# A change to a kernel

A Trainium2 kernel in Tile. Each change is traced through the code before it is run; then its result is given, and at the end why.

## The inputs

From the reference program:

~~~python
D_MODEL = 1024
BATCH = 1
SEQ = 256
DEPTH = 2
GRID_W = 64
CTX_LEN = 256
D_MIX = D_MODEL
NA_HEADS = 8
NA_HEAD_DIM = 64
NA_WIDTH = NA_HEADS * NA_HEAD_DIM
NA_KR = 8
NA_KC = 16
DN_HEAD_DIM = 128
DN_WIDTH = D_MIX - NA_WIDTH
DN_HEADS = DN_WIDTH // DN_HEAD_DIM
DN_CONV = 5
DN_CHUNK = 64
ROPE_THETA = 10000.0
D_FF_DENSE = 2816
N_EXPERTS = 8
TOP_K = 2
D_FF_EXPERT = 3584
N_DENSE = (DEPTH + 1) // 2
N_MOE = DEPTH // 2
DEEPNORM_ALPHA = (2.0 * DEPTH) ** 0.25
DEEPNORM_BETA = (8.0 * DEPTH) ** -0.25
P_IN = 3 * NA_WIDTH + 4 * DN_WIDTH + 4 * DN_HEADS
LN_EPS = 1e-5
RMS_EPS = 1e-6
kernel_name = 'hybrid_natten_gdn_moe_diffusion_block'
_drawn_inputs = setup_inputs
def setup_inputs(seed: int = 0) -> dict:
    key = jax.random.key(seed)
    ks = jax.random.split(key, 32)
    f32 = jnp.float32
    D = D_MODEL
    def nrm(k, shape, s):
        return jax.random.normal(k, shape, f32) * s
    dt = jnp.exp(jax.random.uniform(ks[9], (DEPTH, 2, DN_HEADS), f32, math.log(1e-3), math.log(1e-1)))
    return {
        'x': nrm(ks[0], (BATCH, SEQ, D), 1.0),
        'c': nrm(ks[1], (BATCH, D), 1.0),
        'ctx': nrm(ks[2], (BATCH, CTX_LEN, D), 1.0),
        'c_ctx': nrm(ks[3], (D,), 1.0),
        'w_mod': nrm(ks[4], (DEPTH, D, 6 * D), 0.5 * D ** -0.5),
        'b_mod': nrm(ks[5], (DEPTH, 6 * D), 0.02),
        'w_in': nrm(ks[6], (DEPTH, D, P_IN), D ** -0.5),
        'dn_conv_w': nrm(ks[7], (DEPTH, DN_CONV, 3 * DN_WIDTH), DN_CONV ** -0.5),
        'dn_a_log': jnp.log(jax.random.uniform(ks[8], (DEPTH, 2, DN_HEADS), f32, 1.0, 16.0)),
        'dn_dt_bias': dt + jnp.log(-jnp.expm1(-dt)),
        'dn_norm_g': 1.0 + nrm(ks[10], (DEPTH, DN_HEAD_DIM), 0.02),
        'na_rpb': nrm(ks[11], (DEPTH, NA_HEADS, 2 * NA_KR - 1, 2 * NA_KC - 1), 0.1),
        'na_out_g': 1.0 + nrm(ks[12], (DEPTH, NA_WIDTH), 0.02),
        'w_out': nrm(ks[13], (DEPTH, D_MIX, D), DEEPNORM_BETA * D_MIX ** -0.5),
        'ln1_g': 1.0 + nrm(ks[14], (DEPTH, D), 0.02),
        'ln1_b': nrm(ks[15], (DEPTH, D), 0.02),
        'ln2_g': 1.0 + nrm(ks[16], (DEPTH, D), 0.02),
        'ln2_b': nrm(ks[17], (DEPTH, D), 0.02),
        'ffn_w_gate': nrm(ks[18], (N_DENSE, D, D_FF_DENSE), D ** -0.5),
        'ffn_w_up': nrm(ks[19], (N_DENSE, D, D_FF_DENSE), D ** -0.5),
        'ffn_w_down': nrm(ks[20], (N_DENSE, D_FF_DENSE, D), DEEPNORM_BETA * D_FF_DENSE ** -0.5),
        'moe_router': nrm(ks[21], (N_MOE, D, N_EXPERTS), D ** -0.5),
        'moe_w_gate': nrm(ks[22], (N_MOE, N_EXPERTS, D, D_FF_EXPERT), D ** -0.5),
        'moe_w_up': nrm(ks[23], (N_MOE, N_EXPERTS, D, D_FF_EXPERT), D ** -0.5),
        'moe_w_down': nrm(ks[24], (N_MOE, N_EXPERTS, D_FF_EXPERT, D), DEEPNORM_BETA * D_FF_EXPERT ** -0.5),
    }
def setup_inputs(seed=0):
    import zlib
    import numpy as np
    out = dict(_drawn_inputs(seed))
    spreads = {}
    factors = {'b_mod': 3.564, 'dn_a_log': 4.161, 'dn_norm_g': 44.786, 'na_rpb': 8.0, 'na_out_g': 26.511}
    for name, (base, spread) in spreads.items():
        noise = np.random.default_rng([zlib.crc32(name.encode()), seed]).standard_normal(out[name].shape)
        drawn = base * np.exp(spread * noise) if base else spread * noise
        out[name] = __import__('jax').numpy.asarray(drawn.astype(out[name].dtype))
    for name, factor in factors.items():
        out[name] = (out[name] * factor).astype(out[name].dtype)
    return out
~~~

## The kernel

This version passes the check below. Parts that the changes do not touch are left out, as marked.

~~~python
import math
from contextlib import ExitStack
import numpy as np
import concourse.bass as bass
import concourse.tile as tile
from concourse import bacc, mybir
F32 = mybir.dt.float32
F32R = mybir.dt.float32r
I32 = mybir.dt.int32
AF = mybir.ActivationFunctionType
ALU = mybir.AluOpType
AX = mybir.AxisListType
PSUM = bass.MemoryType.PSUM
DRAM = bass.MemoryType.DRAM
P = 128
D = 1024
KD = D // P
# ... lines 18 to 20 left out
NE = 8
ALPHA = 4.0 ** 0.25
# ... lines 23 to 25 left out
def run(*gens):
    gens = list(gens)
    while gens:
        gens = [g for g in gens if next(g, gens) is None]
TURNS = ((0, 0, 7), (3, 0, 7), (1, 0, 4), (4, 0, 7), (1, 4, 7), (5, 0, 7), (2, 0, 4), (6, 0, 7), (2, 4, 7), (7, 0, 7))
ALL = tuple(getattr(mybir.EngineType, n) for n in ("PE", "DVE", "Activation", "Pool", "SP"))
NS = 13
STEPS = (32, 64, 128, 160, 192)
# ... lines 34 to 40 stand in the diff
    def __init__(self, tc, I, out):
# ... lines 42 to 47 stand in the diff
        ]
    def pool(self, stack, name, bufs=1, side=None, space=None):
        kw = dict(name=name, bufs=bufs, reuse_waits="tile")
        if side:
            kw["side"] = side
        if space is not None:
# ... lines 54 to 60 stand in the diff
        self.mm(ps, al, bh, start=False, stop=stop)
    def split(self, hi, lo, src, eng=None, both=False):
        eng.tensor_copy(hi, src) if both else self.nc.scalar.copy(hi, src)
        (eng or self.nc.vector).tensor_tensor(lo, src, hi.bitcast(F32), ALU.subtract)
    def load(self, src):
        if self.early:
            return self.early.pop(0)
        self.nload += 1
        t = self.slots[self.nload % len(self.slots)] if self.slots else self.raw.tile([P, 2048], F32, name="raw", tag="raw")
        self.nc.sync.dma_start(t[:, 0 : src.shape[-1]], src)
        return t
    def wsplit(self, r, w=2048, eng=(None, None), both=False):
        for j in range((w + 1023) // 1024):
            n = min(1024, w - 1024 * j)
            self.nws += 1
            t = self.wslots[self.nws % 4] if self.wslots else self.wsp.tile([P, 2, 1024], F32R, name="ws", tag="ws")
            self.split(t[:, 0, 0:n], t[:, 1, 0:n], r[:, j * 1024 : j * 1024 + n], eng[j], both)
            yield t[:, 0], t[:, 1]
    def big(self, shape=(P, 512), dt=F32, name="big"):
        return self.pb.tile(list(shape), dt, name=name, tag="b")
    def s2(self, shape, dt=F32, name="s2"):
        return self.pt.tile(list(shape), dt, name=name, tag="t")
# ... lines 83 to 88 left out
    def pst(self, tag, shape=(P, 512), name="ps"):
        if tag == "tp" and self.tp is not None:
            return self.tp[:, 0 : math.prod(shape[1:])].rearrange("p (a b) -> p a b", b=shape[-1]) if len(shape) > 2 else self.tp[:, 0 : shape[1]]
        if tag == "e":
            self.ne += 1
            tag = ("acc", "acc", "m")[self.ne % 3]
        kw = dict(bufs=dict(m=1, g=3).get(tag, 2))
        return self.ps.tile(list(shape), F32, name=name, tag=tag, **kw)
    def run(self):
        nc, tc, I = self.nc, self.tc, self.I
        with ExitStack() as top:
            self.const = c = self.pool(top, "const")
            self.dram = top.enter_context(tc.tile_pool(name="scr", bufs=1, space=DRAM))
# ... lines 102 to 107 left out
            early = self.pool(pre, "early")
# ... lines 109 to 133 left out
            self.x1_d = self.dram.tile([4, P, D], F32, name="x1d")
            self.x2_d = self.dram.tile([4, P, D], F32, name="x2d")
            self.mod_queue = [(0, n) for n in range(4, 12)] + [(1, n) for n in range(12)]
            with pre:
# ... lines 138 to 143 left out
                X = self.xtiles()
                xt = [[self.big(name="xt") for _ in range(2)] for i in range(4)]
                nc.gpsimd.dma_start(self.rope, I["rope"])
                steps = [self.xpose_mod(*self.mod_cols(0, 0, w), w, xt[2 * w : 2 * w + 2], X) for w in range(2)]
# ... lines 148 to 160 left out
                x1, ab = self.mixer(1, X, tail, top)
# ... lines 162 to 198 left out
        for _ in range(n):
# ... lines 200 to 228 left out
    def mixer(self, l, X, tail, keep=None):
        nc, tc, I = self.nc, self.tc, self.I
        last = l == 1
        NT = 2 if last else 4
        with ExitStack() as mx:
            C = self.pool(mx, f"c{l}")
# ... lines 235 to 238 left out
            gain = C.tile([P, 2, 4], F32, name="gain")
# ... lines 240 to 263 left out
            def head(kind, h, hl, acc=None):
# ... lines 265 to 277 left out
                tp = self.pst("tp", (P, 4, P), name="ctp")
# ... lines 279 to 298 left out
                xr = x[:, 0:2].rearrange("p i (f w c) -> p (i f) w c", f=2, w=2)
                tr = t1.rearrange("p i (f w c) -> p (i f) w c", f=2, w=2)
# ... lines 301 to 384 left out
            NP = [four(4, f"NP{d}") for d in range(2)]
# ... lines 386 to 438 left out
            na, odn, sz, done = [], {}, {}, {0: False, 1: False, "q": False}
# ... lines 440 to 475 left out
            F = stream()
# ... lines 477 to 527 left out
            def doubling(i, d):
                Y = NP[d][i]
# ... lines 530 to 572 left out
            if last:
                x1 = self.pool(keep, "x1", side="right").tile([P, 2, D], F32, name="x1")
                na = [self.big(name="na") for _ in range(NT)]
            else:
                late = self.pool(mx, "late")
                na = [late.tile([P, 512], F32, name=f"na{i}") for i in range(NT)]
            fill(plan["pre"])
            S, V = {}, {}
# ... lines 581 to 628 left out
    def recur(self, sq, st, d, kT, k_d, v_d, YD, beta, ex, S, V):
# ... lines 630 to 657 left out
        if not end:
            sp = self.pst("g", (P, 4, P), name="sp")
# ... lines 660 to 742 left out
    def attention(self, l, heads, tl, qaT, kaT, VA, na):
        nc = self.nc
        for h in heads:
# ... lines 746 to 750 left out
            for i in tl:
# ... lines 752 to 754 left out
                sp = self.pst("acc", name="sps")[:, 0:w]
# ... lines 756 to 767 left out
                tp = self.pst("tp", (P, 4, P), name="ptp")
# ... lines 769 to 780 left out
    def merged(self, k0, src, gain, ms):
        nc = self.nc
        for k in range(4):
            m2 = self.big((P, 2, 256), F32R, name="m2")
            mh, ml = m2[:, 0], m2[:, 1]
            tp = self.pst("tp", (P, 256), name="mtp")
# ... lines 787 to 831 left out
        yield from self.merged(4, [flat(t) for t in o], gain, ms)
    def row(self, l, c, w, alloc):
        ts = []
        for hf in range(2):
# ... lines 836 to 843 left out
    def merge_out(self, l, w, ms, xs, gr, tags=("acc", "g")):
        st = [self.st.tile([P, 2, 6], F32, name="bst", tag="bst") for i in range(2)]
        tok = lambda i, k: [t[:, i * P : (i + 1) * P] for t in ms[k]]
        for hf in range(2):
# ... lines 848 to 862 left out
    def merge_out_last(self, l, ms, xs, gr, x1):
        nc = self.nc
        st = [self.st.tile([P, 2, 6], F32, name="bst", tag="bst") for i in range(2)]
        tok = lambda i, k: [t[:, i * P : (i + 1) * P] for t in ms[k]]
        ws = [[], []]
        def weights(hf):
            for q in range(2):
                r = self.load(self.I["w_out"][l, hf, q])
                for kk in range(4):
                    ws[hf].append([self.big(dt=F32R, name="wo") for _ in range(2)])
                    self.split(*ws[hf][-1], r[:, 512 * kk : 512 * kk + 512])
# ... lines 874 to 876 left out
        for hf in range(2):
# ... lines 878 to 913 left out
    def ln_rows(self, l, which):
        gb = []
# ... lines 916 to 921 left out
    def norm_mod(self, l, which, w, xs, lm, ch, X, dst):
        nc = self.nc
        sc, sh = self.mod_of_norm(l, which, lm, ch, w)
        ts = xs[0:2]
# ... lines 926 to 931 left out
        gb = self.ln_rows(l, which)
# ... lines 933 to 939 left out
    def ffn(self, X, tail):
        nc, I = self.nc, self.I
        m = self.mods[0]
        for half in range(2):
            H = []
            for f in range(11):
# ... lines 946 to 949 left out
                    H.append([tile(f"H{b}") for b in "hl"])
# ... lines 951 to 953 left out
                def up(acc, hl, cs):
# ... lines 955 to 970 left out
                sg = self.s2([P, 512], name="sg")
# ... lines 972 to 980 left out
            for w in (None,) if half == 0 else (1, 0):
                tl = range(4) if w is None else (2 * w, 2 * w + 1)
                if w is not None:
                    st = [self.st.tile([P, 2, 6], F32, name="bst", tag="bst") for i in range(2)]
                    steps = self.norm_mod(0, 1, w, [xs[i] for i in tl] + [st], 1, 0, X2, self.x2_d if w == 0 else None)
                for hf in range(2):
                    tags = (("acc", "acc", "tp", "tp"), ("g", "g", "g", "tp"))[hf] if w is None else ("acc", "g")[hf : hf + 1] * 2
                    acc = [self.pst(t, name="dacc") for t in tags]
                    for sl in range(3):
                        wd = 2048 if sl < 2 else 1536
                        r = self.load(I["w_dn"][half, hf, :, 2048 * sl : 2048 * sl + wd])
                        for j, (wh, wl) in enumerate(self.wsplit(r, wd)):
                            for q in range(min(2, wd // 512 - 2 * j)):
                                k = 4 * sl + 2 * j + q
                                s = slice(512 * q, 512 * q + 512)
                                for a, i in zip(acc, tl):
# ... lines 997 to 1000 left out
                    for n, (a, i) in enumerate(zip(acc, tl)):
                        self.residual(xs[i][hf], a, gr[i // 2][hf], 1.0 if half else ALPHA, st[n][:, hf] if half else None)
                if w == 1:
                    self.mod_next(12)
                    run(steps)
        return X2, steps
    def moe(self, x1, ab):
        nc, tc, I = self.nc, self.tc, self.I
        v = nc.vector
        with ExitStack() as st:
            F = self.pool(st, "e")
            F2 = self.pool(st, "e2", bufs=2)
            raw2 = [self.pool(st, f"raw{j}") for j in range(3, NS)]
            wsp2 = self.pool(st, "wsp2", bufs=2)
            rt = F.tile([P, KD, NE], F32, name="rt")
            nc.sync.dma_start(rt, I["router"])
            cons = F.tile([P, NE + 6, NE], F32, name="cons")
            nc.sync.dma_start(cons, I["cons"])
            before = cons[:, 0:NE]
            iota = F.tile([P, 640], F32, name="iota")
            nc.sync.dma_start(iota, I["iota"])
            r = [p.tile([P, 2048], F32, name="raw", tag="raw") for p in [self.raw] * 3 + raw2]
            self.slots = [r[3], r[-1], r[-2], r[1], r[2], r[0], *r[-3:3:-1]]
# ... lines 1024 to 1030 stand in the diff
            xe = F.tile([P, 2, KD, P], F32R, name="xe", tag="x")
            xe = [xe[:, j] for j in range(2)]
            ht = F.tile([P, 2, D], F32, name="ht")
            gyd = self.dram.tile([P, 2, 512], F32, name="gyd")
            lpT = self.pst("e", (NE, 256), name="lpT")
            lgT = F.tile([NE, 256], F32, name="lgT")
            lp = self.pst("e", (P, 2, NE), name="lp")
            lg = F.tile([P, 2, NE], F32, name="lg")
            for i in range(2):
                with tc.high_priority(offset=0 if i else tc.cur_priority - self.mark):
                    tok = slice(i * P, (i + 1) * P)
                    for hf in range(2):
                        pt = self.pst("tp", (P, 4, P), name="xps")
                        for c in range(4):
                            nc.tensor.transpose(pt[:, c], x1[:, i, 512 * hf + c * P : 512 * hf + (c + 1) * P], self.ident)
                        for c in range(4):
                            k = 4 * hf + c
                            a, b = ab[0][:, k : k + 1], ab[1][:, k : k + 1]
                            if i == 0 or c % 2:
                                nc.scalar.activation(hT[:, k, tok], pt[:, c], AF.Identity, scale=a, bias=b)
                            else:
                                v.tensor_scalar(hT[:, k, tok], pt[:, c], a, b, ALU.mult, ALU.add)
                    for k in range(KD):
                        self.mm(lpT[:, tok], rt[:, k], hT[:, k, tok], start=k == 0, stop=k == KD - 1)
                    v.tensor_copy(lgT[:, tok], lpT[:, tok])
                    nc.tensor.transpose(lp[:, i], lgT[:, tok], self.ident[0:NE, 0:NE])
                    for hf in range(2):
                        pt = self.pst("tp", name="xps")
                        for c in range(4):
                            nc.tensor.transpose(pt[:, c * P : (c + 1) * P], hT[:, 4 * hf + c, tok], self.ident)
# ... lines 1061 to 1067 left out
            V = F.tile([P, 8, NE], F32, name="V")
            pos, sel, gate = (V[:, 2 * j : 2 * j + 2] for j in (1, 2, 3))
# ... lines 1070 to 1085 left out
            steps = cons[:, NE + 2, 0:NV].unsqueeze(1)
            above = F.tile([P, NE, NV], F32, name="above")
            full = [P, NE, NV]
            v.tensor_tensor(above, steps.broadcast_to(full), V[:, 0].unsqueeze(2).broadcast_to(full), ALU.is_lt)
            over = F.tile([P, 2, NV], F32, name="over")
            v.tensor_reduce(over[:, 1].unsqueeze(2), above[:, 1:NE].rearrange("p e s -> p s e"), AX.X, ALU.add)
# ... lines 1092 to 1096 left out
            self.which = [0] * len(TURNS)
            base = np.cumsum([0] + [6 * (n1 - n0) for _, n0, n1 in TURNS]).tolist()
            pos = [pos, None]
            def places(e, oh, part=0):
                for i in range(2):
                    pe, se = pos[part][:, i, e : e + 1], sel[:, i, e : e + 1]
                    v.tensor_scalar(oh[:, i], iota[:, 0:P], pe, se, ALU.is_equal, ALU.mult)
            def pick(e, part=0, oh=None):
                if oh is None:
                    oh = F2.tile([P, 2, P], F32, name="oh", tag="oh", bufs=1)
                    places(e, oh, part)
                for q in range(4):
                    gp = self.pst("e", (P, 2, P), name="gp")
                    for c in range(2):
                        k = 2 * q + c
                        for i in range(2):
                            self.mm(gp[:, c], ht[:, i, k * P : (k + 1) * P], oh[:, i], start=i == 0, stop=i == 1)
                    self.split(*(t[:, 2 * q : 2 * q + 2] for t in xe), gp)
# ... lines 1115 to 1138 stand in the diff
            for hf in range(2):
                nc.gpsimd.dma_start(gyd[:, hf], gy[hf])
            v.tensor_reduce(sm[:, :, 0:1], lg, AX.X, ALU.max)
            v.tensor_tensor(gate, lg, sm[:, :, 0:1].broadcast_to([P, 2, NE]), ALU.subtract)
# ... lines 1143 to 1149 stand in the diff
            v.tensor_tensor(gate, gate, sm[:, :, 2:3].broadcast_to([P, 2, NE]), ALU.mult)
            key = F.tile([P, NE], F32, name="key")
            rank = F.tile([P, NE], F32, name="rank")
            turn = F.tile([P, NE, NE], F32, name="turn")
            t5 = F2.tile([P, NE, NE], F32, name="t5", tag="sr")
            v.tensor_tensor(key, V[:, 0], cons[:, NE], ALU.add)
            kj = key.unsqueeze(1).broadcast_to([P, NE, NE])
            ke = key.unsqueeze(2).broadcast_to([P, NE, NE])
# ... lines 1158 to 1161 left out
            v.tensor_reduce(rank, turn, AX.X, ALU.add)
            rj = rank.unsqueeze(1).broadcast_to([P, NE, NE])
            v.tensor_tensor(turn, rj, cons[:, NE + 1].unsqueeze(2).broadcast_to([P, NE, NE]), ALU.is_equal)
            v.tensor_copy(V[:, 1], cons[:, NE + 1])
            t6 = F2.tile([P, 8, NE, NE], F32, name="t6", tag="sg")
            ordered = F.tile([P, 8, NE], F32, name="ordered")
            full = [P, 8, NE, NE]
            v.tensor_tensor(t6, V.unsqueeze(2).broadcast_to(full), turn.unsqueeze(1).broadcast_to(full), ALU.mult)
            v.tensor_reduce(ordered, t6, AX.X, ALU.add)
            later = F.tile([P, 2, NE], F32, name="later")
            v.tensor_scalar(later, ordered[:, 2:4], -float(P), None, ALU.add)
            numbers = F.tile([P, 2, NE], I32, name="numbers")
            ways = F.tile([P, 2, NE], F32, name="ways")
            full = [P, NE, NV]
            v.tensor_tensor(above, steps.broadcast_to(full), ordered[:, 0].unsqueeze(2).broadcast_to(full), ALU.is_lt)
            v.tensor_reduce(ways[:, 0], above, AX.X, ALU.add)
            v.tensor_tensor(ways[:, 1], ways[:, 0], cons[:, NE + 3], ALU.not_equal)
            v.tensor_copy(numbers[:, 1], ordered[:, 1])
# ... lines 1180 to 1192 stand in the diff
                    pe, se = pos[:, i, e : e + 1], sel[:, i, e : e + 1]
                    v.tensor_scalar(oh[:, i, 0:rem], iota[:, 0:rem], pe, se, ALU.is_equal, ALU.mult)
                gp = self.pst("e", (P, KD, rem), name="gp")
                for k in range(KD):
                    for i in range(2):
                        self.mm(gp[:, k], ht[:, i, k * P : (k + 1) * P], oh[:, i, 0:rem], start=i == 0, stop=i == 1)
                nc.scalar.copy(xr, gp)
            def any_routing():
# ... lines 1201 to 1206 stand in the diff
                places(TURNS[1][0], ohs[0])
                for t, (e, n0, n1) in enumerate(TURNS):
                    if t + 1 < len(TURNS):
                        e1 = TURNS[t + 1][0]
                        self.which[t + 1] = nc.values_load(
                            numbers[0:1, 1, e1 : e1 + 1], engines=[mybir.EngineType.SP], min_val=0, max_val=NE - 1
                        )
                    ear = ([self.slots[(base[t] + i + 1) % NS] for i in range(min(NS, base[t + 1] - base[t]))], [] if t else split)
                    def ahead(w, t=t):
                        if w and t + 1 < len(TURNS):
                            self.load_ahead(t + 1)
                    def again(w):
                        if w:
                            self.nload = base[t]
# ... lines 1221 to 1223 left out
                    def few(b0, rem, ear=ear, ahead=ahead, back=lambda: None, part=0):
                        self.nload = base[t] + len(ear[0])
                        self.expert(t, ear, b0, rem, F2, xe, Y, ogT, ahead, back, sel, pos[part:], iota, some)
                    def go(w):
                        if w < NV:
# ... lines 1229 to 1235 stand in the diff
                        with tc.If(way == ways[0], preferred_fallthrough_block=False) as cmp:
                            go(ways[0])
                        with cmp.Else():
                            others(ways[1:])
                    with tc.If(way != ORDER[e][0], preferred_fallthrough_block=True, label=f"turn{t}" if t else None) as cmp:
                        others(ORDER[e][1:])
                    with cmp.Else():
                        go(ORDER[e][0])
                    if t + 1 < len(TURNS):
                        now = self.st.tile([P, 2], I32, name="now", tag="now")
                        v.scalar_tensor_tensor(now, ogT[:, 0, 0:2].bitcast(F32), 0.0, ways[:, :, e1], ALU.mult, ALU.add)
                        way = nc.values_load(now[0:1, 0:1], min_val=0, max_val=NV)
# ... lines 1248 to 1257 stand in the diff
                yf, self.tp = (self.pst("tp", name=n) for n in ("yf", "tp"))
                which = [None]
                for e in range(1, NE):
                    which.append(
                        nc.values_load(numbers[0:1, 1, e : e + 1], engines=[mybir.EngineType.SP], min_val=0, max_val=NE - 1)
                    )
                def tokens(e, tag):
                    b0, rem = WAYS[USUAL[e]]
                    if e and b0:
                        pick(e)
                    xr = F2.tile([P, KD, rem], F32, name="xr", tag="xr" + tag, bufs=1) if rem else None
# ... lines 1269 to 1331 stand in the diff
                    nc.gpsimd.tensor_tensor(mv[:, 1:2], mv[:, 1:2], self.mhalf[:, 0:1], ALU.pow)
                    for hf, t in enumerate(ts):
                        v.scalar_tensor_tensor(t, t, mv[:, 0:1], gb[:, hf], ALU.subtract, ALU.mult)
                    for hf, t in enumerate(ts):
                        v.scalar_tensor_tensor(t, t, mv[:, 1:2], gb[:, 2 + hf], ALU.mult, ALU.add)
# ... lines 1337 to 1341 left out
    def source(self, name, t, *at):
        a = self.I[name]
        if not t:
            return a[(TURNS[0][0], *at)]
        return a[(bass.ds(self.which[t], 1), *at)].rearrange("o p c -> (o p) c")
    def load_ahead(self, t):
        _, n0, n1 = TURNS[t]
        src = []
        for n in range(n0, n1 + 1):
            src += [("m_gu", t, n, w, h) for h, w in np.ndindex(2, 2)] if n < n1 else []
            src += [("m_dn", t, 2 * (n - 1) + j) for j in range(2)] if n > n0 else []
        return [self.load(self.source(*a)) for a in src[:NS]]
    def parts(self, src, split, done):
# ... lines 1355 to 1365 stand in the diff
                down(hid, 4 * (n - 1) + 2 * j2 + j, part)
    def expert_chunks(self, t, early, gateup, act, down, spread, ahead, back, split=True):
        self.early, done = list(early[0]), list(early[1])
        self.nws = 0
        _, n0, n1 = TURNS[t]
        at = lambda name, *at: self.source(name, t, *at)
        hid = None
        for n in range(n0, n1 + 1):
# ... lines 1374 to 1384 stand in the diff
                self.way_down(at, n, down, hid, split, done)
            hid = nxt
        ahead(1)
    def expert(self, t, early, b0, rem, F2, xe, Y, ogT, ahead, back, sel, pos, iota, some):
        e, n0, n1 = TURNS[t]
        xr = None
        if rem:
            xr = F2.tile([P, KD, rem], F32, name="xr", tag="xrm", bufs=1)
            if b0:
                some(e, rem, pos[1], xr)
            else:
                self.nc.vector.tensor_add(xr, *(t.bitcast(F32)[:, :, 0:rem] for t in xe))
        gateup, act, down, spread = self.expert_parts(e, n0, n1, b0, rem, F2, xe, xr, Y, ogT, sel, pos, iota, "m")
        self.expert_chunks(t, early, gateup, act, down, spread, ahead, back, split=b0 > 0)
    def expert_parts(self, e, n0, n1, b0, rem, F2, xe, xr, Y, ogT, sel, pos, iota, tag):
        nc = self.nc
        nr = 3 if rem else 1
        o0 = int(tag == "f")
        def spread():
            if tag == "m" and (not rem or not b0):
                nc.gpsimd.memset((ogT[:, 1:3] if b0 else ogT[:, 0]).bitcast(F32), 0.0)
            og = F2.tile([P, 3, 2, P], F32, name="og", tag="og", bufs=1)
            for i in range(2):
                pe, se = pos[0][:, i, e : e + 1], sel[:, i, e : e + 1]
                if b0:
                    nc.vector.tensor_scalar(og[:, 0, i], iota[:, 0:P], pe, se, ALU.is_equal, ALU.mult)
                for r in range(1, nr):
# ... lines 1412 to 1422 stand in the diff
            first, last = k == 0, k == n - 1
            if rem == 32:
                g, first, last = g + 2 * (k % 2), k < 2, k >= n - 2
            self.mm(out[g * rem : (g + 1) * rem], x, w, start=first, stop=last, tile_position=(0, g * rem))
        def gateup(k0, parts):
            if k0 == 0:
                for w in range(0 if b0 else 2, 3 if rem else 2):
                    acc[w] = self.pst("e", name="ga")
            for w, (r, hl) in enumerate(parts if b0 else ()):
                for q in range(2):
                    k, s = k0 + q, slice(512 * q, 512 * q + 512)
                    x = [t[:, k] for t in xe]
                    self.mm3(acc[w], *x, hl[0][:, s], hl[1][:, s], k == 0, k == KD - 1)
            if rem:
                wait.append((k0, parts))
                if not b0 or k0 % 4:
                    for k0, parts in wait:
                        for q in range(2):
                            for w, (r, hl) in enumerate(parts):
# ... lines 1442 to 1458 stand in the diff
                if rem == 64:
                    nc.scalar.activation(sr[up], acc[2][0:64], AF.Silu)
                    nc.vector.tensor_tensor(sr[up], sr[up], acc[2][up], ALU.mult)
                else:
                    both = F2.tile([64, 512], F32, name="both", tag="sg")
                    nc.scalar.copy(both, acc[2][64:128])
# ... lines 1465 to 1476 stand in the diff
            for j in range(2 if b0 else 0):
                c = slice(512 * j, 512 * j + 512)
                h = [t[:, k % 4] for t in hid[0:2]]
# ... lines 1480 to 1486 stand in the diff
                    held.clear()
        return gateup, act, down, spread
def rope_tables():
    t = np.arange(256)
    inv = (10000.0 ** (-np.arange(32, dtype=np.float32) / np.float32(32))).astype(np.float32)
    cos, sin = np.zeros((256, 128), np.float32), np.zeros((256, 128), np.float32)
    for f, pos in enumerate((t // 64, t % 64)):
        ang = pos.astype(np.float32)[:, None] * inv
        cf, sf = np.cos(ang).astype(np.float32), np.sin(ang).astype(np.float32)
# ... lines 1496 to 1499 left out
    r = np.stack([cos, sin]).reshape(2, 2, P, 128)
    return np.ascontiguousarray(r.transpose(2, 0, 1, 3))
def layout(i):
    ca = np.ascontiguousarray
    a = {}
    j = np.arange(P)
    tri = lambda m: m.astype(np.float32)
    lo = j[:, None] <= j[None, :]
    hi = j[:, None] >= j[None, :]
    a["cst"] = ca(np.stack([np.eye(P, dtype=np.float32), tri(lo), tri(hi), tri(~lo), tri(~hi)], 1))
    a["sel"] = ca(np.stack([tri(j % 32 == 0), tri(j % 32 == 1)], 1))
    a["rope"] = rope_tables()
    cc = np.stack([i["c"].reshape(-1), i["c_ctx"].reshape(-1)])
# ... lines 1513 to 1548 left out
    steps = np.array([*STEPS, 999, 999, 999])
# ... lines 1550 to 1574 left out
~~~

## The check

Each version is built for the chip and then run in the instruction-level simulator with its race detector on. The run must end, and the outputs must be finite and agree with the reference within bounds. A version can fail by a data race, a semaphore race, a deadlock, NaN or inf, wrong values, a read of memory that it has not written, or a refusal by the build. The simulator fills memory that was never written with NaN and refuses most reads of bytes that still belong to an earlier tile. Tile gives a tile its slot at its first write; tiles of one tag take their slots in the order in which the code first writes them, while other ready work may be reordered; a deadlock over slots is found when the kernel is built.

## Change 1, to the kernel above

~~~diff
--- before.py
+++ after.py
@@ -34,7 +34,7 @@
 NV = len(STEPS)
 USUAL = (2, 4, 3, 1, 1, 0, 0, 0)
 MANY, FEW = (0, 1, 2), (3, 4, 5, 6, 7)
-LEAD = 10
+LEAD, TAIL = 16, 12
 ORDER = ((2, 0, 3, 4, 5, 1), (4, 0, 1, 2, 5, 3), (3, 0, 1, 2, 5, 4), (1, 2, 3, 4, 0), (1, 2, 0), *[(0, 2, 1)] * 3)
 WAYS = ((0, 32), (0, 64), (P, 0), (P, 32), (P, 64))
 class Kern:
@@ -42,6 +42,7 @@
         self.tc, self.nc, self.I, self.out = tc, tc.nc, I, out
         self.nload, self.nws, self.ne = 0, 0, 0
         self.early, self.slots, self.wslots, self.first, self.tp = [], [], [], None, None
+        self.in_order = False
         self.plan = [
             dict(k=[0, 0, 1, 0], tri=[1, 0, 1, 0], sub=[2, 2, 1, 2, 2, 2, 3, 2], pre=0, per=1.75),
             dict(k=[0, 0, 1, 1], tri=[1, 1, 0, 0], sub=[1, 1, 0, 1, 0, 0, 0, 0], pre=2, per=1.3),
@@ -54,7 +55,12 @@
             kw = dict(name=name, bufs=bufs, space=space)
         return stack.enter_context(self.tc.tile_pool(**kw))
     def mm(self, *a, **k):
-        self.nc.tensor.matmul(*a, **k)
+        self.next(self.nc.tensor.matmul(*a, **k))
+    def tr(self, *a):
+        self.next(self.nc.tensor.transpose(*a))
+    def next(self, ins):
+        if self.in_order:
+            self.tc.keep_in_program_order(ins)
     def mm3(self, ps, ah, al, bh, bl, start, stop):
         self.mm(ps, ah, bl, start=start, stop=False)
         self.mm(ps, ah, bh, start=False, stop=False)
@@ -1024,7 +1030,8 @@
             self.wslots = [p.tile([P, 2, 1024], F32R, name="ws", tag="ws") for p in [self.wsp] * 2 + [wsp2] * 2]
             self.nload, self.nws = 0, 0
             early = self.load_ahead(0)
-            gb = [[F2.tile([P, 512], F32, name="gb", tag=t) for hf in range(2)] for t in ("hh", "hl")]
+            gb = [F2.tile([P, 512], F32, name="gb", tag=t, bufs=1) for t in ("yh", "og", "xrm", "xrf")]
+            gb = [gb[0:2], gb[2:4]]
             for j, hf in np.ndindex(2, 2):
                 nc.sync.dma_start(gb[j][hf], I["ln"][j, 1:2, 512 * hf : 512 * hf + 512].broadcast_to([P, 512]))
             hT = F.tile([P, KD, 256], F32, name="hT", tag="x")
@@ -1115,24 +1122,30 @@
             Y = [self.pst("g", name=f"y{j}") for j in range(3)]
             ogT = F.tile([P, 3, 256], F32R, name="ogT")
             ogF = F.tile([P, 2, 256], F32R, name="ogF")
-            def put_back(e, Y=Y, ogT=ogT, js=(2, 0, 1)):
+            def put_back(e, Y=Y, ogT=ogT, js=(2, 0, 1), room=None, gain=None):
                 ye, o0 = {}, int(0 not in js)
                 for j, tl, th in ((2, "sr", "og"), (0, "sg", "sr"), (1, "sg", "yh")):
                     if j not in js:
                         continue
                     yl = F2.tile([P, 512], F32R, name="yl", tag=tl)
                     yh = F2.tile([P, 512], F32R, name="yh", tag=th, bufs=2 if th == "sr" else 1)
-                    self.split(yh, yl, Y[j])
+                    y = Y[j]
+                    if gain is not None:
+                        y = F2.tile([P, 512], F32, name="yg", tag="yh", bufs=1)
+                        v.tensor_tensor(y, Y[j], gain, ALU.mult)
+                    self.split(yh, yl, y)
                     ye[j] = yh, yl
-                for i in range(2):
-                    tok = slice(i * P, i * P + P)
-                    for hf in range(2):
-                        sp = self.pst("tp", name="sp")
-                        parts = [(o, y) for o, j in ((1 + hf, 2), (0, hf)) if j in js for y in ye[j]]
-                        for n, (o, y) in enumerate(parts):
-                            self.mm(sp, ogT[:, o - o0, tok], y, start=n == 0, stop=n == len(parts) - 1)
-                        ya = x1[:, i, 512 * hf : 512 * hf + 512]
-                        v.scalar_tensor_tensor(ya, sp, gate[:, i, e : e + 1], ya, ALU.mult, ALU.add)
+                def piece(i, hf):
+                    sp = room[2 * i + hf] if room else self.pst("tp", name="sp")
+                    parts = [(o, y) for o, j in ((1 + hf, 2), (0, hf)) if j in js for y in ye[j]]
+                    for n, (o, y) in enumerate(parts):
+                        self.mm(sp, ogT[:, o - o0, i * P : i * P + P], y, start=n == 0, stop=n == len(parts) - 1)
+                    ya = x1[:, i, 512 * hf : 512 * hf + 512]
+                    v.scalar_tensor_tensor(ya, sp, gate[:, i, e : e + 1], ya, ALU.mult, ALU.add)
+                return [lambda i=i, hf=hf: piece(i, hf) for i, hf in np.ndindex(2, 2)]
+            def all_of(steps):
+                for step in steps:
+                    step()
             pick(0)
             gy = [F2.tile([P, 512], F32, name="gy", tag="sg") for hf in range(2)]
             self.row(1, 40, 0, lambda hf: gy[hf])
@@ -1143,7 +1156,7 @@
             nc.scalar.activation(gate, gate, AF.Exp)
             for t in self.wslots:
                 nc.gpsimd.tensor_copy(t[:, 0, 0:1], gate[:, 1, 0:1])
-            split = [list(self.wsplit(r, eng=[None, nc.gpsimd])) for r in early[0:2]]
+            split = [list(self.wsplit(r)) for r in early[0:2]]
             v.tensor_tensor(gate, gate, sel, ALU.mult)
             v.tensor_reduce(sm[:, :, 1:2], gate, AX.X, ALU.add)
             v.reciprocal(sm[:, :, 2:3], sm[:, :, 1:2])
@@ -1180,13 +1193,13 @@
             pos, sel, gate = [ordered[:, 2:4], later], ordered[:, 4:6], ordered[:, 6:8]
             x1d = self.dram.tile([P, 2 * D], F32, name="x1a")
             ohs = [F.tile([P, 2, P], F32, name=f"oh{j}") for j in range(2)]
-            for i, hf in np.ndindex(2, 2):
-                x = x1[:, i, 512 * hf : 512 * hf + 512]
-                nc.gpsimd.tensor_tensor(x, x, gb[0][hf], ALU.mult)
-                nc.gpsimd.tensor_tensor(x, x, gb[1][hf], ALU.add)
-            nc.gpsimd.tensor_scalar(x1, x1, ALPHA, None, ALU.mult)
-            nc.gpsimd.dma_start(x1d, x1.rearrange("p i c -> p (i c)"))
-            nc.gpsimd.memset(x1, 0.0)
+            def gains():
+                for i, hf in np.ndindex(2, 2):
+                    x = x1[:, i, 512 * hf : 512 * hf + 512]
+                    v.scalar_tensor_tensor(x, x, ALPHA, gb[0][hf], ALU.mult, ALU.mult)
+                    v.scalar_tensor_tensor(x, gb[1][hf], ALPHA, x, ALU.mult, ALU.add)
+                nc.gpsimd.dma_start(x1d, x1.rearrange("p i c -> p (i c)"))
+                nc.gpsimd.memset(x1, 0.0)
             def some(e, rem, pos, xr):
                 oh = F2.tile([P, 2, P], F32, name="oh", tag="oh", bufs=1)
                 for i in range(2):
@@ -1201,6 +1214,7 @@
                 for y in Y:
                     x = xe[1][:, 4:8].bitcast(F32)
                     v.tensor_scalar(y.rearrange("p (a b) -> p a b", a=4), x, 0.0, None, ALU.mult)
+                gains()
                 self.nload = len(early)
                 v.tensor_copy(numbers[:, 0], ways[:, 0])
                 way = nc.values_load(numbers[0:1, 0, 0:1], min_val=0, max_val=NV)
@@ -1229,7 +1243,7 @@
                             few(*WAYS[w])
                         else:
                             few(P, 0, ahead=again)
-                            few(P, 0, (ear[0], []), back=lambda: put_back(e), part=1)
+                            few(P, 0, (ear[0], []), back=lambda: all_of(put_back(e)), part=1)
                     def others(ways):
                         if len(ways) == 1:
                             return go(ways[0])
@@ -1248,10 +1262,11 @@
                         far = nc.values_load(now[0:1, 1:2], min_val=0, max_val=1)
                         tc.mark_branch_hint_location(f"turn{t + 1}", far, ALL)
                         pick(e1, oh=ohs[t % 2])
-                        put_back(e)
+                        all_of(put_back(e))
                         if t + 2 < len(TURNS):
                             places(TURNS[t + 2][0], ohs[(t + 1) % 2])
-                put_back(TURNS[-1][0])
+                all_of(put_back(TURNS[-1][0]))
+                rest()
                 finish()
             def usual_routing():
                 self.nload = len(early)
@@ -1269,63 +1284,99 @@
                     if rem:
                         some(e, rem, pos[b0 // P], xr)
                     return xr
+                todo, back = [], []
+                def step():
+                    if todo:
+                        todo.pop(0)()
+                def settle(steps):
+                    while steps:
+                        steps.pop(0)()
                 def stream(ranks, Y, ogT, tag):
-                    last, xr = None, tokens(ranks[0], tag)
+                    xr = tokens(ranks[0], tag)
                     for j, e in enumerate(ranks):
                         b0, rem = WAYS[USUAL[e]]
-                        self.early, done = [], list(split) if e == 0 else []
+                        left, done = (list(early), list(split)) if e == 0 else ([], [])
                         parts = self.expert_parts(e, 0, 7, b0, rem, F2, xe, xr, Y, ogT, sel, pos, iota, tag)
                         gateup, act, down, spread = parts
-                        at = lambda name, *at: self.I[name][(bass.ds(which[e], 1), *at)].rearrange("o p c -> (o p) c") if e else self.I[name][(0, *at)]
+                        def at(name, *at, e=e):
+                            a = self.I[name]
+                            return a[(bass.ds(which[e], 1), *at)].rearrange("o p c -> (o p) c") if e else a[(0, *at)]
                         hid = None
                         for n in range(8):
-                            self.early = left if e == 0 else []
-                            nxt = None
+                            self.early = left
+                            nxt, steps = None, []
                             if n < 7:
-                                self.gate_up(at, n, gateup, b0 > 0, done)
-                                nxt = act()
+                                self.gate_up(at, n, gateup, b0 > 0, done, step)
+                                settle(back)
+                                nxt, steps = act()
                             elif j + 1 < len(ranks):
                                 xr = tokens(ranks[j + 1], tag)
-                            if n == 0 and last is not None:
-                                put_back(*last)
+                            if n:
+                                settle(todo)
+                                self.way_down(at, n, down, hid, b0 > 0, done)
+                            todo.extend(steps)
                             if n == 3:
-                                spread()
-                            if n:
-                                self.way_down(at, n, down, hid, b0 > 0, done)
+                                settle(todo)
+                                todo.extend(spread())
                             hid = nxt
                             self.early = []
-                            yield 4 * (n < 7) + 2 * (n > 0)
-                        last = e, Y, ogT, ((2,) if rem else ()) + ((0, 1) if b0 else ())
-                    put_back(*last)
-                left = list(early)
+                            if n < 7:
+                                yield
+                        settle(back)
+                        js = ((2,) if rem else ()) + ((0, 1) if b0 else ())
+                        last = e == FEW[-1]
+                        room = [Y[0], Y[1], Y[2], self.tp] if b0 else [Y[2], self.tp] * 2
+                        back.extend(put_back(e, Y, ogT, js, room, gain() if last else None))
+                        yield
+                cost = [3 * (b > 0) + {0: 0, 32: 1, 64: 2}[r] for b, r in (WAYS[w] for w in USUAL)]
+                weights = lambda n: 4 * (n < 7) + 2 * (n > 0)
+                queues = [[(weights(n), cost[e] * weights(n)) for e in ranks for n in range(8)] for ranks in (MANY, FEW)]
                 streams = [stream(MANY, Y, ogT, "m"), stream(FEW, [None, None, yf], ogF, "f")]
-                total = [42 * len(MANY) - LEAD, 42 * len(FEW)]
-                got = [-LEAD, 0]
-                while any(streams):
-                    j = min((j for j in range(2) if streams[j]), key=lambda j: got[j] / total[j])
-                    n = next(streams[j], None)
-                    if n is None:
-                        streams[j] = None
-                    else:
-                        got[j] += n
+                total = [sum(x) for x in zip(*queues[0], *queues[1])]
+                got, taken = [0, 0], [0, 0]
+                def uneven(j):
+                    (n, c), m = queues[j][0], sum(x for x, _ in queues[1])
+                    soon, late = j and taken[0] < LEAD, j and queues[0] and m - n < TAIL
+                    return bool(soon or late), abs((got[0] + n) / total[0] - (got[1] + c) / total[1])
+                self.in_order = True
+                ready = None
+                gain = lambda: ready
+                while any(queues):
+                    j = min((j for j in range(2) if queues[j]), key=uneven)
+                    n, c = queues[j].pop(0)
+                    got = [got[0] + n, got[1] + c]
+                    taken[j] += n
+                    if not queues[0] and len(queues[1]) == 1:
+                        ready = rest()
+                    next(streams[j])
+                    if sum(taken) == 4:
+                        gains()
+                settle(back)
+                self.in_order = False
                 self.tp = None
                 finish()
+            def rest():
+                xa, gy = (self.slots[(self.nload + j) % NS] for j in (1, 2))
+                self.nload += 2
+                nc.sync.dma_start(xa, x1d)
+                nc.sync.dma_start(gy[:, 0:1024], gyd.rearrange("p h c -> p (h c)"))
+                for g in range(4):
+                    nc.sync.dma_start(gy[32 * g : 32 * g + 32, 1024:1536], gyd[32 * g : 32 * g + 32, g % 2])
+                for i, hf in np.ndindex(2, 2):
+                    c = slice(512 * hf, 512 * hf + 512)
+                    v.tensor_tensor(x1[:, i, c], x1[:, i, c], gy[:, c], ALU.mult)
+                    v.tensor_add(x1[:, i, c], x1[:, i, c], xa[:, 1024 * i + 512 * hf : 1024 * i + 512 * hf + 512])
+                return gy[:, 1024:1536]
             def finish():
                 gb = self.slots[(self.nload + 1) % NS].rearrange("p (j c) -> p j c", j=4)
                 for j in range(4):
                     row = I["ln"][2 + j // 2, 1:2, 512 * (j % 2) : 512 * (j % 2) + 512]
                     nc.sync.dma_start(gb[:, j], row.broadcast_to([P, 512]))
-                xa = self.slots[(self.nload + 2) % NS].rearrange("p (i c) -> p i c", i=2)
-                nc.sync.dma_start(xa.rearrange("p i c -> p (i c)"), x1d)
-                gy = self.slots[(self.nload + 3) % NS].rearrange("p (h c) -> p h c", c=512)
-                nc.sync.dma_start(gy[:, 0:2], gyd)
                 for i in range(2):
                     bst = self.st.tile([P, 2, 6], F32, name="bst", tag="bst")
                     mv = self.st.tile([P, 2], F32, name="mv", tag="mv")
                     ts = [x1[:, i, 512 * hf : 512 * hf + 512] for hf in range(2)]
                     for hf in range(2):
-                        v.tensor_tensor(ts[hf], ts[hf], gy[:, hf], ALU.mult)
-                        v.tensor_add(ts[hf], ts[hf], xa[:, i, 512 * hf : 512 * hf + 512])
                         v.bn_stats(bst[:, hf], ts[hf])
                     v.bn_aggr(mv, bst)
                     v.tensor_scalar(mv[:, 1:2], mv[:, 1:2], LN_EPS, None, ALU.add)
@@ -1355,11 +1406,12 @@
         r = self.load(src)
         hls = iter(done.pop(0)) if done and split else self.wsplit(r) if split else iter([None, None])
         return ((r[:, 1024 * j : 1024 * j + 1024], hl) for j, hl in enumerate(hls))
-    def gate_up(self, at, n, gateup, split, done):
+    def gate_up(self, at, n, gateup, split, done, between=lambda: None):
         for half in range(2):
             gu = [self.parts(at("m_gu", n, w, half), split, done) for w in range(2)]
             for j in range(2):
                 gateup(4 * half + 2 * j, [next(g) for g in gu])
+            between()
     def way_down(self, at, n, down, hid, split, done):
         for j2 in range(2):
             for j, part in enumerate(self.parts(at("m_dn", 2 * (n - 1) + j2), split, done)):
@@ -1374,11 +1426,14 @@
             nxt = None
             if n < n1:
                 self.gate_up(at, n, gateup, split, done)
-                nxt = act()
+                nxt, steps = act()
+                for step in steps:
+                    step()
                 if n == n0:
                     back()
                 if n == (n0 + n1) // 2:
-                    spread()
+                    for step in spread():
+                        step()
             else:
                 ahead(0)
             if hid is not None:
@@ -1412,11 +1467,13 @@
                     c0 = P * r + 256 * (rem == 64)
                     pr = pos[b0 // P][:, i, e : e + 1]
                     nc.vector.tensor_scalar(og[:, r, i], iota[:, c0 : c0 + P], pr, se, ALU.is_equal, ALU.mult)
-            for r in range(0 if b0 else 1, nr):
-                ot = self.pst("tp", (P, 256), name="ot")
-                for i in range(2):
-                    nc.tensor.transpose(ot[:, i * P : (i + 1) * P], og[:, r, i], self.ident)
-                nc.vector.tensor_copy(ogT[:, r - o0], ot)
+            def across(r0, r1):
+                ot = self.pst("tp", (P, r1 - r0, 256), name="ot")
+                for r in range(r0, r1):
+                    for i in range(2):
+                        self.tr(ot[:, r - r0, i * P : (i + 1) * P], og[:, r, i], self.ident)
+                nc.vector.tensor_copy(ogT[:, r0 - o0 : r1 - o0], ot)
+            return [lambda r0=r0, r1=r1: across(r0, r1) for r0, r1 in ((0, 1 if b0 else 0), (1, nr)) if r1 > r0]
         acc = {}
         y, yr = Y[0:2], Y[2]
         def side(out, g, k, n, x, w):
@@ -1442,17 +1499,18 @@
                                 side(acc[2], w, k0 + q, KD, xr[:, k0 + q], r[:, 512 * q : 512 * q + 512])
                     wait.clear()
         def act():
-            hh = hl = hr = None
+            hid, steps = [None] * 3, []
             if b0:
-                hh = F2.tile([P, 4, P], F32R, name="hh", tag="hh")
-                hl = F2.tile([P, 4, P], F32R, name="hl", tag="hl")
                 sg = F2.tile([P, 512], F32, name="sg", tag="sg")
                 nc.scalar.activation(sg, acc[0], AF.Silu)
                 nc.vector.tensor_tensor(sg, sg, acc[1], ALU.mult)
-                tp = self.pst("tp", (P, 4, P), name="htp")
-                for j in range(4):
-                    nc.tensor.transpose(tp[:, j], sg[:, j * P : (j + 1) * P], self.ident)
-                self.split(hh, hl, tp)
+                def main():
+                    hid[0:2] = (F2.tile([P, 4, P], F32R, name=t, tag=t) for t in ("hh", "hl"))
+                    tp = self.pst("tp", (P, 4, P), name="htp")
+                    for j in range(4):
+                        self.tr(tp[:, j], sg[:, j * P : (j + 1) * P], self.ident)
+                    self.split(*hid[0:2], tp)
+                steps.append(main)
             if rem:
                 sr = F2.tile([P, 512], F32, name="sr", tag="sr")
                 up = slice(rem, 2 * rem)
@@ -1465,12 +1523,14 @@
                     nc.vector.tensor_tensor(both, both, acc[2][0:64], ALU.add)
                     nc.scalar.activation(sr[up], both[0:32], AF.Silu)
                     nc.vector.tensor_tensor(sr[up], sr[up], both[up], ALU.mult)
-                tr = self.pst("tp", (P, 4, rem), name="htr")
-                for j in range(4):
-                    nc.tensor.transpose(tr[:, j], sr[up, j * P : (j + 1) * P], self.ident[up, up])
-                hr = F2.tile([P, 4, rem], F32, name="hr", tag="hr" + tag)
-                nc.any.tensor_copy(hr, tr)
-            return hh, hl, hr
+                def others():
+                    hid[2] = F2.tile([P, 4, rem], F32, name="hr", tag="hr" + tag)
+                    tr = self.pst("tp", (P, 4, rem), name="htr")
+                    for j in range(4):
+                        self.tr(tr[:, j], sr[up, j * P : (j + 1) * P], self.ident[up, up])
+                    nc.any.tensor_copy(hid[2], tr)
+                steps.append(others)
+            return hid, steps
         held, wait = [], []
         def down(hid, k, part):
             r, hl = part
@@ -1480,7 +1540,7 @@
                 self.mm3(y[j], *h, hl[0][:, c], hl[1][:, c], k == 4 * n0, k == 4 * n1 - 1)
             if rem:
                 held.append((k, r))
-                if k % 2:
+                if k % 4 == 3 or (k % 2 and not b0):
                     for kk, r in held:
                         for j in range(2):
                             side(yr, j, kk - 4 * n0, 4 * (n1 - n0), hid[2][:, kk % 4], r[:, 512 * j : 512 * j + 512])
~~~

### Trace

1. The hunks in order.
- `LEAD, TAIL = 16, 12`: scheduling constants.
- `in_order`, `mm`, `tr`, `next`: TensorE instructions pinned to program order in `usual_routing`.
- `gb`: moves from tags `hh`, `hl` (2 slots each) to `yh`, `og`, `xrm`, `xrf` (1 slot each).
- `put_back`: returns four deferred pieces; PSUM `room`; `yg` under tag `yh`.
- `split`: default engines.
- `gains()`: scaling of `x1`, store to `x1d`, memset; now called inside both routings.
- `any_routing`: `gains()`, `all_of`, `rest()`.
- `usual_routing`: `todo`, `back`, new queue order, `ready`.
- `rest`, `finish`: final gain and residual move out of `finish`; two raw slots.
- `gate_up`, `expert_chunks`: `between`, step lists.
- `across`: `tp` tile up to (P, 2, 256).
- `act`: transposes deferred.
- `down`: `held` flushes every 4 when `b0`.

2. Arithmetic of `gains`. The first line gives x·ALPHA·g and the second adds ALPHA·b, which equals the old ALPHA·(x·g + b). Both inputs are SBUF from partition 0. The first pop is rank 0, n = 0, weight 4, so `sum(taken) == 4` fires once. That is ahead of every `put_back`, so the memset precedes each accumulation into `x1`.

3. Early loads. `early` holds 13 loads. `soon` blocks FEW while `taken[0] < 16`. Rank 0 takes 4, 6 and 6 loads, sums 4, 10, 16. All 13 are consumed before FEW's first load, and load 14 reuses slot 1, whose readers were traced in the straight code ahead of the routings. The four `wslots` filled by `split` are consumed in half 0 of n = 0.

4. Does `todo` ever leave `hid` unfilled? `act` adds at most 2 steps, `spread` at most 2, and `gate_up` calls `between()` twice. For n ≥ 1, `settle(todo)` stands before `way_down(at, n, down, hid, ...)`. At n = 3 the list is settled before `spread()` is appended. At n = 7 `steps` is empty, so `todo` is empty when `put_back` runs. `hid` is complete at each use.

5. Slots held by deferred pieces. For rank 1 (`WAYS[4]` = (128, 64)) `put_back` takes both `sr` slots, both `sg` slots, `og` and `yh`. The next trip of either stream runs `gate_up`, then `settle(back)`, then `act()`, so the readers are traced before a new `sr` or `sg` tile is written. A next trip with n = 7 requests new tiles only for `oh`, `xr` and the `e` banks before it reaches `settle(back)`, which stands before its own `put_back`. `spread` with `og` at n = 3 also follows a `settle(back)`. No cycle arises among these tiles.

6. `room`. Pieces write `Y[0]`, `Y[1]`, `Y[2]`, `self.tp`, or `yf` and `self.tp` twice each. The splits that read `Y[j]` are traced before any piece. Each piece opens with `start=n == 0` over the full bank and is read at once. The Trainium skill, "PSUM — Partial Sum Buffer", states that a first matmul clears the bank's written-bits and overwrites, so `Y[2]`, not written by rank 0's matmuls, is safe as a target. The stream's next `down` comes at n = 1, after `settle(back)` at n = 0, and starts afresh at `k == 4 * n0`.

7. `rest()` timing. `late` keeps at least 12 of FEW's weight while MANY is not empty. The tail weights are 6, 6, 2, so at least n = 5, 6, 7 of rank 7 remain. Rank 2's pieces settle in the first FEW trip after MANY's last, at the latest n = 5. `ready = rest()` fires when n = 6 is popped, with every rank but 7 already in `x1`. With `nload` = N, `gy` is slot N+2; loads N+3 to N+10 follow and `finish` takes N+11, all below N+15, so `gy` survives until `gain` is read.

8. Layout of `gain`. Rank 7 has `rem` = 32, and `side` uses `g + 2 * (k % 2)`, so quadrant g of `yf` holds half g % 2. The load `gyd[32 * g : 32 * g + 32, g % 2]` matches, given equal rows in `gyd`; the body of `row` is left out. `v.tensor_tensor(y, Y[j], gain, ...)` has one PSUM input, which is legal. With `js` = (2,), the tags are `sr`, `og`, `yh`, all distinct.

9. `across` and `down`. (P, 2, 256) is 512 fp32, one bank. For tag `f`, `o0` = 1 and rows 1:3 land in `ogF[:, 0:2]`. For (128, 0) only (0, 1) remains. With `b0`, `held` flushes at k = 3, 7, …, 27, spans two raw slots of 13 and one `hid`, and ends empty.

10. Space. `xrm` and `xrf` already reach 8 × 64 × 4 = 2048 bytes, the size of one `gb` tile; `yh` is 2048 and `og` 3072. Nothing grows.

11. Can `yh`, `og`, `xrm`, `xrf` be handed on? The four `gb` tiles are written by `nc.sync.dma_start(gb[j][hf], ...)` near the top of `moe`, and each takes the only slot of its tag. In the passing version all readers of `gb` stood in the straight code ahead of the routings, so the slots came free there. Now the only readers are in `gains()`, traced once in `any_routing` and once in `usual_routing`.

12. The lines that call the two routings are left out. The printed lines show them as alternatives: each resets `self.nload = len(early)` and each ends in `finish()`, and both are traced over the same `gb`. Tile releases a tile after all of its accessors, and it schedules a conditional block as a unit that does not interleave with outside work. `gb` is then released only once the accessors in both routings are behind it. Whichever routing is traced first needs the slots earlier: in `usual_routing`, `tokens(3, "f")` writes `xr` under `xrf` after 16 loads and `spread` writes `og` at n = 3; in `any_routing`, `expert` writes `xrm` in turn 0. Such a write waits for a release that itself waits for the end of the block holding the write. Other printed tiles that live across a branch, such as `self.slots`, `self.wslots`, `ohs` and `Y`, keep their slots and hand nothing on inside one. No printed line closes this wait. Release placement inside a branch is left open here.

13. Weighing. Steps 2 to 10 close on printed lines, and the values should agree if the kernel builds. The open fault is step 12: single-slot tags held by tiles from before the branch, read in both routings, and requested again inside them. It would be met at build time on every schedule, ahead of any run. It depends on the release standing after both routings, which is the main uncertainty; a release per branch would let the version pass. The forecast is a deadlock over slots found by the build.

Verdict before the run: it deadlocks (chance of passing: 36 in 100).

### Result

The version deadlocked.

~~~text
DeadlockException: Deadlock detected!
Tile og_11029 (needed by I-11030, InstTensorScalarPtr from kernel.py::1469) is waiting for a slot of tag 'og' (without tag= or offset=, a tile's tag is its name) of pool 'e2' (bufs=1); all of that tag's slots are held by gb_10249.
Tile xr_10849 (needed by I-10870, InstTensorCopy from kernel.py::1212) is waiting for a slot of tag 'xrf' of pool 'e2' (bufs=1); all of that tag's slots are held by gb_10251.
Tile oh_11868 (needed by I-11869, InstTensorScalarPtr from kernel.py::1110) is waiting for a slot of tag 'oh' (without tag= or offset=, a tile's tag is its name) of pool 'e2' (bufs=1); all of that tag's slots are held by oh_11276.
If the tiles on a line above must be live at the same time, raise bufs= for their tag or give some of them another tag.
  line 1631, in kernel: with tile.TileContext(nc, schedule_with_timeline_sim=True) as tc:
~~~

## Trying a fix

Step 12 of the trace found it: `gb_10249` holds the only `og` slot that `spread` needs at line 1469, and `gb_10251` the only `xrf` slot that `some` needs at 1212. The third line, `oh_11868` behind `oh_11276`, likely follows from the pinned TensorE order.

~~~diff
--- before.py
+++ after.py
@@ -1031,8 +1031,4 @@
             self.nload, self.nws = 0, 0
             early = self.load_ahead(0)
-            gb = [F2.tile([P, 512], F32, name="gb", tag=t, bufs=1) for t in ("yh", "og", "xrm", "xrf")]
-            gb = [gb[0:2], gb[2:4]]
-            for j, hf in np.ndindex(2, 2):
-                nc.sync.dma_start(gb[j][hf], I["ln"][j, 1:2, 512 * hf : 512 * hf + 512].broadcast_to([P, 512]))
             hT = F.tile([P, KD, 256], F32, name="hT", tag="x")
             xe = F.tile([P, 2, KD, P], F32R, name="xe", tag="x")
@@ -1195,4 +1191,8 @@
             ohs = [F.tile([P, 2, P], F32, name=f"oh{j}") for j in range(2)]
             def gains():
+                gb = [F2.tile([P, 512], F32, name="gb", tag=t, bufs=1) for t in ("yh", "og", "xrm", "xrf")]
+                gb = [gb[0:2], gb[2:4]]
+                for j, hf in np.ndindex(2, 2):
+                    nc.sync.dma_start(gb[j][hf], I["ln"][j, 1:2, 512 * hf : 512 * hf + 512].broadcast_to([P, 512]))
                 for i, hf in np.ndindex(2, 2):
                     x = x1[:, i, 512 * hf : 512 * hf + 512]
~~~

Each routing now writes and reads its own four `gb` tiles inside `gains()`, so their release needs no accessor in the other routing. `gains()` precedes every `yh`, `og`, `xrm` and `xrf` request of its routing, and the slot sizes stay the same. The risks are a reader of `gb` in a left-out line, which would lose its name, and a second deadlock in the pinned TensorE order that this one hid. Neither shows in the printed lines. Chance of passing: 76 in 100.

The patched version passed the check.

The build now orders all instructions and the check passes, which confirms that `gb` tiles written and read inside one routing release their slots in time; the run does not separate a release after each block from one after both, and the patched version was not run on a chip. The patch leaves every `oh` tile as it was, so the wait of `oh_11868` went away with the waits on `gb`. The patch cures the fault and keeps `gains()` where the change put it. It gives up issuing the four `gb` loads ahead of the branch.

## Why change 1 failed

A tile is released after all of its accessors, and a conditional block is scheduled as one unit, so a tile written before a branch and read in both of its arms cannot free its slot inside the arm that is ordered first. This follows from how Tile generates releases and schedules conditional blocks; the messages show only who holds the slots, and the `xrf` tile they name exists only in `usual_routing`. In the passing kernel `gb` sat under `hh` and `hl`, and its readers stood in straight code ahead of the routings.

On a chip. The build stops while the instructions are being ordered, so no program exists and nothing reaches a chip.

The trace in hindsight. Steps 11 and 12 decided it, with the right cause; the message names two of step 12's three tags, `og` and `xrf`. Step 12 rested on the left-out calls of the routings, and the result settles the doubt that step 13 left open: `gb` is not released within a routing in time. The patched version passed with `gains()` still called in both routings, so the calls themselves were sound and the tiles written outside them were at fault.

Step 7 holds on a recount: rank 7's last entries weigh 6, 6 and 2, and `m - n < TAIL` keeps all three back while MANY is not empty. Step 8 rested on the left-out `row`.

To carry over. When a change moves a tile's readers from straight code into alternative branches while its first write stays outside, check whether any tile inside a branch needs a slot of the same tag. If the moved tiles hold every slot of that tag, such a request in the arm that is ordered first waits on a release that cannot come before that arm ends.
